# A change to a kernel

A Trainium2 kernel in Tile. Each change is traced through the code before it is run; then its result is given, and at the end why.

## The inputs

From the reference program:

~~~python
D_MODEL = 1024
BATCH = 1
SEQ = 256
DEPTH = 2
CHUNK = 64
N_META = 16
META_PAD = CHUNK - N_META
HEAD_DIM = 64
A_HEADS = 8
IDX_HEADS = 8
IDX_DIM = 64
DSA_MAX_K = 256
A_QBLK = 64
B_HEADS = 8
B_VDIM = 2 * HEAD_DIM
C_HEADS = 8
C_KV_HEADS = 2
C_WINDOW = 128
C_WIN_CHUNKS = C_WINDOW // CHUNK
D_WIDTH = 512
POOL_WINDOWS = (2, 4, 8, 16)
D_GROUP = D_WIDTH // len(POOL_WINDOWS)
D_FF = 2816
EPS = 1e-6
NEG = -1e30
EVEN_SIZES = ([A_HEADS * HEAD_DIM] * 3 + [IDX_HEADS * IDX_DIM, IDX_DIM, IDX_HEADS]
              + [B_HEADS * HEAD_DIM] * 2 + [B_HEADS * B_VDIM] * 2)
EVEN_IN = sum(EVEN_SIZES)
EVEN_OUT = A_HEADS * HEAD_DIM + B_HEADS * B_VDIM
ODD_SIZES = [C_HEADS * HEAD_DIM, C_KV_HEADS * HEAD_DIM, C_KV_HEADS * HEAD_DIM, D_WIDTH]
ODD_IN = sum(ODD_SIZES)
ODD_OUT = C_HEADS * HEAD_DIM + D_WIDTH
N_EVEN = (DEPTH + 1) // 2
N_ODD = DEPTH // 2
kernel_name = "hybrid_streaming_dsa_retention_swa_pool"
_drawn_inputs = setup_inputs
def setup_inputs(seed: int = 0) -> dict:
    key = jax.random.key(seed)
    ks = jax.random.split(key, 21)
    f32 = jnp.float32
    nrm = lambda k, shape, fan: jax.random.normal(k, shape, f32) * fan ** -0.5
    gain = lambda k, shape: 1.0 + 0.05 * jax.random.normal(k, shape, f32)
    return {
        "x": jax.random.normal(ks[0], (BATCH, SEQ, D_MODEL), f32),
        "meta_tokens": jax.random.normal(ks[1], (N_META, D_MODEL), f32),
        "ffn1_norm": gain(ks[2], (DEPTH, D_MODEL)),
        "ffn1_w_in": nrm(ks[3], (DEPTH, D_MODEL, 2 * D_FF), D_MODEL),
        "ffn1_w_out": nrm(ks[4], (DEPTH, D_FF, D_MODEL), D_FF),
        "mix_norm": gain(ks[5], (DEPTH, D_MODEL)),
        "ffn2_norm": gain(ks[6], (DEPTH, D_MODEL)),
        "ffn2_w_in": nrm(ks[7], (DEPTH, D_MODEL, 2 * D_FF), D_MODEL),
        "ffn2_w_out": nrm(ks[8], (DEPTH, D_FF, D_MODEL), D_FF),
        "ev_w_in": nrm(ks[9], (N_EVEN, D_MODEL, EVEN_IN), D_MODEL),
        "ev_a_q_norm": gain(ks[10], (N_EVEN, HEAD_DIM)),
        "ev_a_k_norm": gain(ks[11], (N_EVEN, HEAD_DIM)),
        "ev_w_out": nrm(ks[12], (N_EVEN, EVEN_OUT, D_MODEL), EVEN_OUT),
        "od_w_in": nrm(ks[13], (N_ODD, D_MODEL, ODD_IN), D_MODEL),
        "od_c_q_norm": gain(ks[14], (N_ODD, HEAD_DIM)),
        "od_c_k_norm": gain(ks[15], (N_ODD, HEAD_DIM)),
        "od_c_sinks": 0.5 * jax.random.normal(ks[16], (N_ODD, C_HEADS), f32),
        "od_d_mix": nrm(ks[17], (N_ODD, len(POOL_WINDOWS), D_GROUP, D_GROUP), D_GROUP),
        "od_d_scale": gain(ks[18], (N_ODD, D_WIDTH)),
        "od_w_out": nrm(ks[19], (N_ODD, ODD_OUT, D_MODEL), ODD_OUT),
    }
def setup_inputs(seed=0):
    import zlib
    import numpy as np
    out = dict(_drawn_inputs(seed))
    spreads = {}
    factors = {'ev_a_q_norm': 8.0,
     'ev_a_k_norm': 8.0,
     'od_c_q_norm': 8.0,
     'od_c_k_norm': 8.0,
     'od_c_sinks': 8.0,
     'od_d_scale': 3.092}
    for name, (base, spread) in spreads.items():
        noise = np.random.default_rng([zlib.crc32(name.encode()), seed]).standard_normal(out[name].shape)
        drawn = base * np.exp(spread * noise) if base else spread * noise
        out[name] = __import__('jax').numpy.asarray(drawn.astype(out[name].dtype))
    for name, factor in factors.items():
        out[name] = (out[name] * factor).astype(out[name].dtype)
    return out
~~~

## The kernel

This version passes the check below.

~~~python
import math
from contextlib import ExitStack
import numpy as np
import concourse.bass as bass
import concourse.tile as tile
from concourse import mybir
from concourse._compat import with_exitstack
F32 = mybir.dt.float32
F32R = mybir.dt.float32r
AF = mybir.ActivationFunctionType
OP = mybir.AluOpType
AX = mybir.AxisListType
D = 1024
T = 272
META = 16
SEQ = 256
KD = D // 128
FF = 2816
KF = FF // 128
EPS = 1e-6
NEG = -1e30
GONE = -3e38
EV_OFF = dict(aq=0, ak=512, av=1024, iq=1536, ik=2048, bq=2120, bk=2632, bv=3144, bg=4168)
OD_OFF = dict(cq=0, ck=512, cv=640, dx=768)
def _late_last_k(groups, kn, late):
    out = [(g, k) for g in groups[:late] for k in range(kn - 1)]
    out += [(g, kn - 1) for g in groups[:late]]
    out += [(g, k) for g in groups[late:] for k in range(kn)]
    return out
def order_ffn_in():
    return _late_last_k([(p, j) for j in range(KF) for p in range(2)], KD, 2)
def order_ffn_out():
    return [(m, k) for m in range(KD) for k in range(KF)]
EV_GROUPS = ([("ik", 0)] + [("iq", i) for i in range(4)] + [("ak", i) for i in range(4)]
             + [("aq", i) for i in range(4)] + [("av", i) for i in range(4)]
             + [("bk", i) for i in range(4)] + [("bq", i) for i in range(4)]
             + [("bg", i) for i in range(8)] + [("bv", i) for i in range(8)])
OD_GROUPS = ([("ck", 0), ("cv", 0)] + [("cq", i) for i in range(4)] + [("dx", i) for i in range(4)])
def order_ev_in():
    return _late_last_k(EV_GROUPS, KD, 2)
def order_od_in():
    return _late_last_k(OD_GROUPS, KD, 2)
def order_ev_out():
    a, b = range(4), range(4, 8)
    return ([(m, k) for m in a for k in range(4)] + [(m, k) for m in a for k in range(4, 11)]
            + [(m, 11) for m in a] + [(m, k) for m in b for k in range(12)])
def order_od_out():
    a, b = range(4), range(4, 8)
    return ([(m, k) for m in a for k in range(4, 8)] + [(m, k) for m in a for k in range(4)]
            + [(m, k) for m in b for k in (4, 5, 6, 7, 0, 1, 2, 3)])
PHASES = [("ffn_in", 0, 0), ("ffn_out", 0, 0), ("ev_in",), ("ev_out",), ("ffn_in", 1, 0), ("ffn_out", 1, 0),
          ("ffn_in", 0, 1), ("ffn_out", 0, 1), ("od_in",), ("od_out",), ("ffn_in", 1, 1), ("ffn_out", 1, 1)]
ORDERS = dict(ffn_in=order_ffn_in, ffn_out=order_ffn_out, ev_in=order_ev_in, ev_out=order_ev_out,
              od_in=order_od_in, od_out=order_od_out)
UNIT = 8
N_UNITS = sum(len(ORDERS[p[0]]()) for p in PHASES) // UNIT
def chunk_units():
    sizes, left = [1, 1], N_UNITS - 2
    while left:
        n = min(2, left)
        sizes.append(n)
        left -= n
    return sizes
class Weights:
    RAW, RING, AHEAD = 3, 6, 4
    def __init__(self, nc, pool, w):
        self.nc, self.pool, self.w = nc, pool, w
        self.sizes = chunk_units()
        self.first = [sum(self.sizes[:i]) for i in range(len(self.sizes))]
        self.chunk_of = [c for c, n in enumerate(self.sizes) for _ in range(n)]
        self.raw, self.parts = {}, {}
        self.loaded = self.split_to = self.i = 0
    def load(self, upto):
        while self.loaded < min(upto, len(self.sizes)):
            c = self.loaded
            n = self.sizes[c] * UNIT * 128
            t = self.pool.tile([128, 2 * UNIT * 128], F32, tag="raw", name="raw", bufs=self.RAW)
            ap = bass.AP(tensor=self.w.tensor, offset=self.w.offset + self.first[c] * UNIT * 128 * 128,
                         ap=[[n, 128], [1, n]])
            self.nc.sync.dma_start(t[:, :n], ap)
            self.raw[c] = t
            self.loaded += 1
    def split(self, upto):
        while self.split_to < min(upto, N_UNITS):
            u = self.split_to
            c = self.chunk_of[u]
            self.load(c + 1)
            o = (u - self.first[c]) * UNIT * 128
            src = self.raw[c][:, o:o + UNIT * 128]
            hi = self.pool.tile([128, UNIT * 128], F32R, tag="whi", name="whi", bufs=self.RING)
            lo = self.pool.tile([128, UNIT * 128], F32R, tag="wlo", name="wlo", bufs=self.RING)
            self.nc.scalar.activation(hi, src, AF.Copy)
            self.nc.vector.tensor_tensor(lo, src, hi.bitcast(F32), op=OP.subtract)
            self.parts[u] = (hi, lo)
            self.parts.pop(u - self.RING, None)
            if u == self.first[c] + self.sizes[c] - 1:
                self.raw.pop(c)
            self.split_to += 1
            self.load(c + self.RAW)
    def next(self):
        u, j = divmod(self.i, UNIT)
        if j == 0:
            self.split(u + self.AHEAD)
        self.i += 1
        hi, lo = self.parts[u]
        s = slice(j * 128, (j + 1) * 128)
        return hi[:, s], lo[:, s]
class Trunk:
    def __init__(self, tc, ctx, a, out):
        self.tc, self.nc, self.a, self.out = tc, tc.nc, a, out
        self.keep = ctx.enter_context(tc.tile_pool(name="keep", bufs=1))
        self.psum = ctx.enter_context(tc.tile_pool(name="psum", bufs=4, space=bass.MemoryType.PSUM))
        self.ring = ctx.enter_context(tc.tile_pool(name="ring", bufs=1))
        ctx.enter_context(tc.manual_schedule())
        self.w = Weights(self.nc, self.ring, a["w"])
        self.clock = 0
        self.tasks = []
    def spawn(self, gen):
        self.tasks.append([self.clock, gen])
    def run_tasks(self):
        for t in list(self.tasks):
            while t[1] is not None and t[0] <= self.clock:
                try:
                    t[0] = self.clock + max(1, next(t[1]) or 1)
                except StopIteration:
                    t[1] = None
                    self.tasks.remove(t)
    def tick(self):
        self.clock += 1
        self.run_tasks()
    def drain(self, done=lambda: False):
        while self.tasks and not done():
            self.tick()
    def bank(self, tag):
        return self.psum.tile([128, 512], F32, tag="bank", name=tag, bufs=8)
    def mmw(self, ps, hi, lo, start, stop):
        mm = self.nc.tensor.matmul
        wh, wl = self.w.next()
        mm(ps, wh, hi, start=start, stop=False)
        mm(ps, wh, lo, start=False, stop=False)
        mm(ps, wl, hi, start=False, stop=stop)
        self.tick()
    def rsqrt(self, out, mean, on=None):
        nc = self.nc
        on = on or nc.vector
        n = [128, out.shape[-1]]
        r0 = self.keep.tile([128, T], F32, tag="rs0", name="rs0", bufs=2)[:, :n[1]]
        u = self.keep.tile([128, T], F32, tag="rs1", name="rs1", bufs=2)[:, :n[1]]
        nc.scalar.activation(r0, mean, AF.Abs_reciprocal_sqrt, bias=self.eps)
        nc.vector.scalar_tensor_tensor(u, mean, EPS, r0, op0=OP.add, op1=OP.mult)
        if on is nc.vector:
            on.scalar_tensor_tensor(u, u, -0.5, r0, op0=OP.mult, op1=OP.mult)
            on.scalar_tensor_tensor(out, u, 1.5, r0, op0=OP.add, op1=OP.mult)
        else:
            on.tensor_tensor(u, u, r0, op=OP.mult)
            on.tensor_scalar(u, u, -0.5, 1.5, op0=OP.mult, op1=OP.add)
            on.tensor_tensor(out, u, r0, op=OP.mult)
    def prep_x(self, m, norm, c):
        nc = self.nc
        g = self.par[:, norm * KD + m:norm * KD + m + 1]
        hi = self.keep.tile([128, T], F32R, tag="xhi", name="xhi", bufs=KD)
        lo = self.keep.tile([128, T], F32R, tag="xlo", name="xlo", bufs=KD)
        nc.scalar.activation(hi[:, c], self.h[m][:, c], AF.Copy, scale=g)
        nc.vector.scalar_tensor_tensor(lo[:, c], self.h[m][:, c], g, hi[:, c].bitcast(F32),
                                       op0=OP.mult, op1=OP.subtract)
        self.x[m] = (hi, lo)
    def finish(self, m, ps, coef, norm, c):
        nc = self.nc
        h = self.h[m][:, c]
        nc.vector.scalar_tensor_tensor(h, ps, coef, h, op0=OP.mult, op1=OP.add)
        if norm is None:
            nc.sync.dma_start(self.out[m * 128:(m + 1) * 128, :], h)
            return
        self.prep_x(m, norm, c)
        if m == 0:
            self.acc = self.keep.tile([128, T], F32, tag="acc", name="acc", bufs=2)
            nc.gpsimd.tensor_tensor(self.acc[:, c], h, h, op=OP.mult)
        else:
            sq = self.keep.tile([128, T], F32, tag="sq", name="sq", bufs=2)
            nc.gpsimd.tensor_tensor(sq[:, c], h, h, op=OP.mult)
            nc.gpsimd.tensor_tensor(self.acc[:, c], self.acc[:, c], sq[:, c], op=OP.add)
    def norm_r(self, c):
        n = c.stop - c.start
        ps = self.bank("sd")[:, :n]
        if self.acc is None:
            for m in range(KD):
                self.nc.tensor.matmul(ps, self.ones_d, self.sq0[m], start=(m == 0), stop=(m == KD - 1))
        else:
            self.nc.tensor.matmul(ps, self.ones_d, self.acc[:, c], start=True, stop=True)
        r = self.keep.tile([128, T], F32, tag="r", name="r", bufs=2)
        self.rsqrt(r[:, c], ps)
        self.r = r
    def start(self):
        nc, a, keep = self.nc, self.a, self.keep
        self.par = keep.tile([128, a["par"].shape[1]], F32, name="par")
        nc.scalar.dma_start(self.par, a["par"])
        hall = keep.tile([128, KD, T], F32, name="h")
        for s in (slice(0, 2), slice(2, 8)):
            nc.scalar.dma_start(hall[:, s, :], a["h0"][:, s, :])
        self.h = [hall[:, m, :] for m in range(KD)]
        self.w.load(Weights.RAW)
        self.ident = keep.tile([128, 128], F32, name="ident")
        nc.scalar.dma_start(self.ident, a["ident"])
        self.eps = keep.tile([128, 1], F32, name="eps")
        nc.vector.memset(self.eps, EPS)
        self.ones_d = keep.tile([128, 128], F32, name="ones_d")
        nc.gpsimd.memset(self.ones_d, 1.0 / D)
        self.ones_v = keep.tile([128, 128], F32, name="ones_v")
        nc.gpsimd.memset(self.ones_v, 1.0 / 128)
        self.ones_h = keep.tile([128, 128], F32, name="ones_h")
        nc.gpsimd.memset(self.ones_h, 0.0)
        for s in (slice(0, 64), slice(64, 128)):
            nc.gpsimd.memset(self.ones_h[s, s], 1.0 / 64)
        self.x, self.sq0, self.acc = {}, [], None
    def first_x(self, tmp):
        c = slice(0, T)
        for m in range(KD):
            self.prep_x(m, 0, c)
            sq = tmp.tile([128, T], F32, tag="sq0", name="sq0", bufs=KD)
            self.nc.gpsimd.tensor_tensor(sq, self.h[m], self.h[m], op=OP.mult)
            self.sq0.append(sq)
    def ffn(self, c, next_norm, first=False):
        nc = self.nc
        with ExitStack() as es:
            hp = es.enter_context(self.tc.tile_pool(name="ffn", bufs=1))
            if first:
                self.first_x(hp)
            hid, banks = {}, {}
            def act(j, pg, pu):
                r = self.r[:, c]
                gr = hp.tile([128, T], F32, tag="gr", name="gr", bufs=2)
                ur = hp.tile([128, T], F32, tag="ur", name="ur", bufs=2)
                nc.vector.tensor_tensor(gr[:, c], pg, r, op=OP.mult)
                nc.vector.tensor_tensor(ur[:, c], pu, r, op=OP.mult)
                nc.scalar.activation(gr[:, c], gr[:, c], AF.Silu)
                yield 2
                nc.vector.tensor_tensor(ur[:, c], gr[:, c], ur[:, c], op=OP.mult)
                hi = hp.tile([128, T], F32R, tag="hhi", name="hhi", bufs=KF)
                lo = hp.tile([128, T], F32R, tag="hlo", name="hlo", bufs=KF)
                nc.scalar.activation(hi[:, c], ur[:, c], AF.Copy)
                yield 2
                nc.vector.tensor_tensor(lo[:, c], ur[:, c], hi[:, c].bitcast(F32), op=OP.subtract)
                hid[j] = (hi, lo)
            n = c.stop - c.start
            done = {}
            for (p, j), k in order_ffn_in():
                if (p, j) not in banks:
                    banks[p, j] = self.bank("mm")[:, :n]
                hi, lo = self.x[k]
                d = done[p, j] = done.get((p, j), 0) + 1
                self.mmw(banks[p, j], hi[:, c], lo[:, c], d == 1, d == KD)
                if p == 1 and d == KD:
                    if j == 0:
                        self.norm_r(c)
                    self.spawn(act(j, banks.pop((0, j)), banks.pop((1, j))))
            for m, k in order_ffn_out():
                if k == 0:
                    ps = self.bank("mm")[:, :n]
                while k not in hid:
                    self.tick()
                hi, lo = hid[k]
                self.mmw(ps, hi[:, c], lo[:, c], k == 0, k == KF - 1)
                if k == KF - 1:
                    self.finish(m, ps, 0.5, next_norm, c)
            self.drain()
    def evac(self, ps, pool, tag, bufs, c=slice(0, T)):
        t = pool.tile([128, T], F32, tag=tag, name=tag, bufs=bufs)
        self.nc.vector.tensor_tensor(t[:, c], ps, self.r[:, c], op=OP.mult)
        return t
    def head_norm(self, raw, gain, pool, tag, bufs, put, c=slice(0, T)):
        nc = self.nc
        sq = pool.tile([128, T], F32, tag="hn_sq", name="hn_sq", bufs=2)[:, c]
        nc.scalar.activation(sq, raw[:, c], AF.Square)
        yield 9
        ps = self.bank("sd")[:, :c.stop - c.start]
        nc.tensor.matmul(ps, self.ones_h, sq, start=True, stop=True)
        rr = pool.tile([128, T], F32, tag="hn_r", name="hn_r", bufs=2)[:, c]
        self.rsqrt(rr, ps, nc.gpsimd)
        yield 6
        t = pool.tile([128, T], F32, tag=tag, name=tag, bufs=bufs)
        nc.vector.scalar_tensor_tensor(t[:, c], raw[:, c], gain, rr, op0=OP.mult, op1=OP.mult)
        put(t)
    def to_tokens(self, raw, put):
        nc = self.nc
        yield 2
        ps = self.bank("sd")
        for i, n in ((0, 128), (1, 128), (2, 16)):
            nc.tensor.transpose(ps[:n, i * 128:(i + 1) * 128], raw[:, i * 128:i * 128 + n], self.ident)
        yield 1
        put(ps)
    def attend(self, pool, st, t, i, qT, kT, v_cols, bias, yhi, ylo, sink=None):
        nc = self.nc
        q0, nk = (META, 144) if t == 0 else (META + 128, T)
        s = pool.tile([128, 2, T], F32, tag="at_s", name="at_s", bufs=2)
        sm = pool.tile([128, 8], F32, tag="at_m", name="at_m", bufs=3)
        mx, neg, tot, inv = (sm[:, 2 * a:2 * a + 2] for a in range(4))
        pss = []
        for p in range(2):
            b = slice(64 * p, 64 * p + 64)
            ps = self.bank("sd")[:, :nk]
            nc.tensor.matmul(ps, qT[b, q0:q0 + 128], kT[b, :nk], start=True, stop=True)
            pss.append(ps)
        for p in range(2):
            nc.vector.tensor_tensor_reduce(s[:, p, :nk], pss[p], bias, 1.0, GONE, OP.add, OP.max, mx[:, p:p + 1])
        if sink is not None:
            nc.vector.tensor_tensor(mx, mx, sink, op=OP.max)
        nc.vector.tensor_scalar(neg, mx, -1.0, None, op0=OP.mult)
        yield 1
        for p in range(2):
            nc.scalar.activation(s[:, p, :nk], s[:, p, :nk], AF.Exp, bias=neg[:, p:p + 1],
                                 accum_out=tot[:, p:p + 1])
        if sink is not None:
            for p in range(2):
                nc.scalar.activation(mx[:, p:p + 1], sink[:, p:p + 1], AF.Exp, bias=neg[:, p:p + 1])
        yield 2
        if sink is not None:
            nc.vector.tensor_tensor(tot, tot, mx, op=OP.add)
        nc.vector.reciprocal(inv, tot)
        for p in range(2):
            nc.vector.tensor_scalar(s[:, p, :nk], s[:, p, :nk], inv[:, p:p + 1], None, op0=OP.mult)
        yield 3
        kts = [(0, 128), (1, nk - 128)] if t == 0 else [(0, 128), (1, 128), (2, 16)]
        pts = []
        for p in range(2):
            ps = self.bank("sd")
            for kt, n in kts:
                nc.tensor.transpose(ps[:n, kt * 128:(kt + 1) * 128], s[:, p, kt * 128:kt * 128 + n], self.ident)
            pt = pool.tile([128, 3 * 128], F32, tag="at_p", name="at_p", bufs=3)
            full = (len(kts) - 1) * 128
            nc.scalar.copy(pt[:, :full], ps[:, :full])
            nc.vector.tensor_copy(pt[:16, full:full + 128], ps[:16, full:full + 128])
            pts.append(pt)
        yield 4
        ps = self.bank("sd")[:, :128]
        for p in range(2):
            b = slice(64 * p, 64 * p + 64)
            for kt, n in kts:
                nc.tensor.matmul(ps[b, :], v_cols(kt, n, p), pts[p][:n, kt * 128:(kt + 1) * 128],
                                 start=(kt == 0), stop=(kt == len(kts) - 1))
        nc.scalar.activation(yhi[:, q0:q0 + 128], ps, AF.Copy)
        yield 1
        nc.vector.tensor_tensor(ylo[:, q0:q0 + 128], ps, yhi[:, q0:q0 + 128].bitcast(F32), op=OP.subtract)
        st["att"] += 1
    def even(self, next_norm):
        nc, a, c = self.nc, self.a, slice(0, T)
        with ExitStack() as es:
            mp = es.enter_context(self.tc.tile_pool(name="ev", bufs=1))
            tag = "ev_t"
            NB = 44
            msk = mp.tile([128, 144 + T], F32, name="msk")
            nc.gpsimd.dma_start(msk, a["adm"])
            adm = (msk[:, :144], msk[:, 144:])
            cau = mp.tile([128, T], F32, name="cau")
            nc.gpsimd.dma_start(cau, a["causal"])
            gq8 = mp.tile([128, 1], F32, name="gq8")
            nc.vector.tensor_scalar(gq8, self.par[:, 48:49], 0.125, None, op0=OP.mult)
            gk = self.par[:, 49:50]
            vA = mp.tile([128, 3, 512], F32, name="vA")
            st = dict(att=0, ret=0, vA=0, iq=0, silu=0)
            got = {n: {} for n in ("iq", "ak", "aq", "bk", "bq", "bg", "y")}
            for i in range(12):
                got["y"][i] = None
            def y_tile(i):
                if got["y"][i] is None:
                    hi = mp.tile([128, T], F32R, tag=tag, name="yhi", bufs=NB)
                    lo = mp.tile([128, T], F32R, tag=tag, name="ylo", bufs=NB)
                    got["y"][i] = (hi, lo)
                return got["y"][i]
            def put_vA(i):
                def put(ps):
                    s = slice(i * 128, (i + 1) * 128)
                    nc.scalar.copy(vA[:, 0:2, s], ps[:, :256].rearrange("p (t d) -> p t d", t=2))
                    nc.vector.tensor_copy(vA[:16, 2, s], ps[:16, 256:384])
                    st["vA"] += 1
                return put
            bias = []
            def indexer():
                ikw, ik2 = st["ikw"], st["ik2"]
                iws, sc = [], []
                yield 8
                for t in range(2):
                    q0 = META + 128 * t
                    ps = self.bank("sd")[:, :128]
                    nc.tensor.transpose(ps, ikw[:, q0:q0 + 128], self.ident)
                    iw = mp.tile([128, 8], F32, tag="iw", name="iw", bufs=2)
                    nc.vector.tensor_scalar(iw, ps[:, 64:72], float(8 ** -0.5 * 64 ** -0.5), None, op0=OP.mult)
                    iws.append(iw)
                    sc.append(mp.tile([128, T], F32, tag="isc", name="isc", bufs=2))
                    yield 1
                for hd in range(8):
                    while hd // 2 not in got["iq"]:
                        yield 1
                    b = slice(64 * (hd % 2), 64 * (hd % 2) + 64)
                    kk = ikw if hd % 2 == 0 else ik2
                    for t in range(2):
                        q0, nk = META + 128 * t, (144, T)[t]
                        ps = self.bank("sd")[:, :nk]
                        nc.tensor.matmul(ps, got["iq"][hd // 2][b, q0:q0 + 128], kk[b, :nk], start=True, stop=True)
                        rl = mp.tile([128, T], F32, tag="irl", name="irl", bufs=3)[:, :nk]
                        nc.scalar.activation(rl, ps, AF.Relu)
                        yield 2
                        prev = adm[t] if hd == 0 else sc[t][:, :nk]
                        nc.vector.scalar_tensor_tensor(sc[t][:, :nk], rl, iws[t][:, hd:hd + 1], prev,
                                                       op0=OP.mult, op1=OP.add)
                m8 = [mp.tile([128, 8], F32, tag="m8", name="m8", bufs=2) for _ in range(2)]
                for rd in range(8):
                    for t in range(2):
                        nc.vector.max(m8[t], sc[t][:, :(144, T)[t]])
                    yield 2
                    for t in range(2):
                        v = sc[t][:, :(144, T)[t]]
                        nc.vector.match_replace(v, m8[t], v, GONE)
                    yield 3
                for t in range(2):
                    v = sc[t][:, :(144, T)[t]]
                    nc.vector.tensor_scalar(v, v, -2e38, NEG, op0=OP.is_ge, op1=OP.mult)
                    bias.append(v)
            def meta_attend():
                n = META
                s = mp.tile([n, 8, n], F32, tag="ms", name="ms", bufs=1)
                sm = mp.tile([n, 3, 8], F32, tag="msm", name="msm", bufs=1)
                for p in range(2):
                    ps = self.bank("sd")[:n, :4 * n]
                    b = slice(64 * p, 64 * p + 64)
                    for i in range(4):
                        nc.tensor.matmul(ps[:, i * n:(i + 1) * n], got["aq"][i][b, :n], got["ak"][i][b, :n],
                                         start=True, stop=True)
                    h = slice(4 * p, 4 * p + 4)
                    ps3 = ps.rearrange("p (h k) -> p h k", h=4)
                    nc.vector.tensor_reduce(sm[:, 0, h], ps3, AX.X, OP.max)
                    nc.vector.tensor_tensor(s[:, h], ps3, sm[:, 0, h].to_broadcast([n, 4, n]), op=OP.subtract)
                nc.scalar.activation(s, s, AF.Exp)
                yield 5
                nc.vector.tensor_reduce(sm[:, 1], s, AX.X, OP.add)
                nc.vector.reciprocal(sm[:, 2], sm[:, 1])
                nc.vector.tensor_tensor(s, s, sm[:, 2].to_broadcast([n, 8, n]), op=OP.mult)
                yield 5
                ps = self.bank("sd")[:n, :8 * n]
                for hd in range(8):
                    nc.tensor.transpose(ps[:, hd * n:(hd + 1) * n], s[:, hd, :], self.ident[:n, :n])
                pt = mp.tile([n, 8 * n], F32, tag="mpt", name="mpt", bufs=1)
                nc.vector.tensor_copy(pt, ps)
                yield 5
                ps = self.bank("sd")
                for p in range(2):
                    for i in range(4):
                        hd, j = 2 * i + p, 4 * p + i
                        nc.tensor.matmul(ps[64 * p:64 * p + 64, i * n:(i + 1) * n], vA[:n, 0, hd * 64:(hd + 1) * 64],
                                         pt[:, j * n:(j + 1) * n], start=True, stop=True)
                for i in range(4):
                    hi, lo = y_tile(i)
                    v = ps[:, i * n:(i + 1) * n]
                    nc.scalar.activation(hi[:, :n], v, AF.Copy)
                    nc.vector.tensor_tensor(lo[:, :n], v, hi[:, :n].bitcast(F32), op=OP.subtract)
                st["att"] += 1
            def attention():
                while len(got["ak"]) < 4 or len(got["aq"]) < 4 or st["vA"] < 4:
                    yield 1
                self.spawn(meta_attend())
                while len(bias) < 2:
                    yield 1
                for t in range(2):
                    for i in range(4):
                        hi, lo = y_tile(i)
                        self.spawn(self.attend(
                            mp, st, t, i, got["aq"][i], got["ak"][i],
                            lambda kt, n, p, i=i: vA[:n, kt, (2 * i + p) * 64:(2 * i + p + 1) * 64],
                            bias[t], hi, lo))
                        yield (5, 8)[t]
            def rope(name, i, raw):
                tab = mp.tile([128, 2, T], F32, tag="tab", name="tab", bufs=3)
                nc.sync.dma_start(tab, a["tab"][:, 4 * (name == "bk") + i])
                sw = mp.tile([128, T], F32, tag="sw", name="sw", bufs=3)
                for q in range(4):
                    d = (q ^ 1) * 32
                    nc.sync.dma_start(sw[d:d + 32, :], raw[q * 32:(q + 1) * 32, :])
                t = mp.tile([128, T], F32, tag=tag, name=tag, bufs=NB)
                yield 10
                nc.gpsimd.tensor_tensor(t, raw, tab[:, 0], op=OP.mult)
                nc.gpsimd.tensor_tensor(sw, sw, tab[:, 1], op=OP.mult)
                nc.gpsimd.tensor_tensor(t, t, sw, op=OP.add)
                got[name][i] = t
            def retain(hd, raw):
                vb = mp.tile([128, 3, 128], F32, tag="vb", name="vb", bufs=2)
                yield 2
                ps = self.bank("sd")
                for i, n in ((0, 128), (1, 128), (2, 16)):
                    nc.tensor.transpose(ps[:n, i * 128:(i + 1) * 128], raw[:, i * 128:i * 128 + n], self.ident)
                nc.scalar.copy(vb[:, 0:2, :], ps[:, :256].rearrange("p (t d) -> p t d", t=2))
                nc.vector.tensor_copy(vb[:16, 2, :], ps[:16, 256:384])
                yield 1
                b = slice(64 * (hd % 2), 64 * (hd % 2) + 64)
                q, k = got["bq"][hd // 2], got["bk"][hd // 2]
                p1, p2 = self.bank("sd"), self.bank("sd")
                nc.tensor.matmul(p1[:, :T], k[b, 0:128], q[b, 0:T], start=True, stop=True)
                nc.tensor.matmul(p2[:, :144], k[b, 128:256], q[b, 128:T], start=True, stop=True)
                nc.tensor.matmul(p2[:16, 144:160], k[b, 256:T], q[b, 256:T], start=True, stop=True)
                s1 = mp.tile([128, T], F32, tag="rt1", name="rt1", bufs=2)
                s2 = mp.tile([128, 160], F32, tag="rt2", name="rt2", bufs=2)
                nc.vector.tensor_tensor(s1, p1[:, :T], cau, op=OP.mult)
                nc.vector.tensor_tensor(s2[:, :144], p2[:, :144], cau[:, :144], op=OP.mult)
                nc.vector.tensor_tensor(s2[:16, 144:160], p2[:16, 144:160], cau[:16, :16], op=OP.mult)
                yield 6
                y = self.bank("sd")[:, :T]
                nc.tensor.matmul(y, vb[:, 0, :], s1, start=True, stop=False)
                nc.tensor.matmul(y[:, 128:T], vb[:, 1, :], s2[:, :144], start=False, stop=False)
                nc.tensor.matmul(y[:, 256:T], vb[:16, 2, :], s2[:16, 144:160], start=False, stop=True)
                sq = mp.tile([128, T], F32, tag="hn_sq", name="hn_sq", bufs=2)
                nc.scalar.activation(sq, y, AF.Square)
                yield 5
                ps = self.bank("sd")[:, :T]
                nc.tensor.matmul(ps, self.ones_v, sq, start=True, stop=True)
                rr = mp.tile([128, T], F32, tag="hn_r", name="hn_r", bufs=2)
                self.rsqrt(rr, ps, nc.gpsimd)
                nc.gpsimd.tensor_tensor(rr, rr, got["bg"][hd], op=OP.mult)
                yield 6
                hi, lo = y_tile(4 + hd)
                yg = mp.tile([128, T], F32, tag="ryg", name="ryg", bufs=2)
                nc.vector.tensor_tensor(yg, y, rr, op=OP.mult)
                nc.scalar.activation(hi, yg, AF.Copy)
                yield 1
                nc.vector.tensor_tensor(lo, yg, hi.bitcast(F32), op=OP.subtract)
                st["ret"] += 1
            banks, done = {}, {}
            for (name, i), k in order_ev_in():
                g = (name, i)
                if g not in banks:
                    banks[g] = self.bank("mm")[:, :T]
                hi, lo = self.x[k]
                d = done[g] = done.get(g, 0) + 1
                self.mmw(banks[g], hi, lo, d == 1, d == KD)
                if d < KD:
                    continue
                if g == ("ik", 0):
                    self.norm_r(c)
                ps = banks.pop(g)
                raw = self.evac(ps, mp, tag, NB)
                if name == "ik":
                    st["ikw"] = raw
                    st["ik2"] = mp.tile([128, T], F32, name="ik2")
                    nc.vector.tensor_copy(st["ik2"][64:128, :], raw[0:64, :])
                    self.spawn(indexer())
                elif name == "iq":
                    got["iq"][i] = raw
                elif name in ("ak", "aq"):
                    self.spawn(self.head_norm(raw, gk if name == "ak" else gq8, mp, tag, NB,
                                              lambda t, n=name, i=i: got[n].__setitem__(i, t)))
                elif name == "av":
                    self.spawn(self.to_tokens(raw, put_vA(i)))
                    if i == 3:
                        self.spawn(attention())
                elif name in ("bk", "bq"):
                    self.spawn(rope(name, i, raw))
                elif name == "bg":
                    got["bg"][i] = raw
                else:
                    if not st["silu"]:
                        st["silu"] = 1
                        for n in range(8):
                            nc.scalar.activation(got["bg"][n], got["bg"][n], AF.Silu)
                    self.spawn(retain(i, raw))
            def ready(k):
                return st["att"] >= 9 if k < 4 else st["ret"] >= k - 3
            banks, done = {}, {}
            for m, k in order_ev_out():
                while not ready(k):
                    self.tick()
                if m not in banks:
                    banks[m] = self.bank("mm")[:, :T]
                hi, lo = got["y"][k]
                d = done[m] = done.get(m, 0) + 1
                self.mmw(banks[m], hi, lo, d == 1, d == 12)
                if d == 12:
                    self.finish(m, banks.pop(m), 1.0, next_norm, c)
            self.drain()
    def odd(self, next_norm):
        nc, a = self.nc, self.a
        c, cx = slice(0, T), slice(META, T)
        with ExitStack() as es:
            mp = es.enter_context(self.tc.tile_pool(name="od", bufs=1))
            tag, NB = "od_t", 20
            msk = mp.tile([128, 144 + T], F32, name="omsk")
            nc.gpsimd.dma_start(msk, a["oadm"])
            bias = (msk[:, :144], msk[:, 144:])
            dmix = mp.tile([128, 4, 128], F32, name="dmix")
            nc.gpsimd.dma_start(dmix, a["dmix"])
            gq8 = mp.tile([128, 1], F32, name="ogq8")
            nc.vector.tensor_scalar(gq8, self.par[:, 50:51], 0.125, None, op0=OP.mult)
            gk = self.par[:, 51:52]
            sinks = self.par[:, 56:64]
            vC = mp.tile([128, 3, 128], F32, name="vC")
            st = dict(att=0, vC=0)
            got = {n: {} for n in ("ck", "cq", "dx")}
            ys = []
            for i in range(8):
                ys.append((mp.tile([128, T], F32R, tag="oyhi", name="oyhi", bufs=8),
                           mp.tile([128, T], F32R, tag="oylo", name="oylo", bufs=8)))
            def put_vC(ps):
                nc.scalar.copy(vC[:, 0:2, :], ps[:, :256].rearrange("p (t d) -> p t d", t=2))
                nc.vector.tensor_copy(vC[:16, 2, :], ps[:16, 256:384])
                st["vC"] = 1
            def attention():
                for i in range(4):
                    while i not in got["cq"] or not got["ck"] or not st["vC"]:
                        yield 1
                    for t in range(2):
                        self.spawn(self.attend(
                            mp, st, t, i, got["cq"][i], got["ck"][0],
                            lambda kt, n, p: vC[:n, kt, p * 64:(p + 1) * 64],
                            bias[t], ys[i][0], ys[i][1], sinks[:, 2 * i:2 * i + 2]))
                        yield (5, 8)[t]
            def pool_mix(g, x):
                w, s, lo = 1, x, 0
                for lv in range(g + 1):
                    lo += w
                    n = mp.tile([128, T], F32, tag="pw", name="pw", bufs=4)
                    nc.gpsimd.tensor_tensor(n[:, lo:], s[:, lo:], s[:, lo - w:T - w], op=OP.add)
                    s, w = n, 2 * w
                yield 4 + 3 * g
                y = mp.tile([128, T], F32, tag="py", name="py", bufs=2)
                nc.vector.scalar_tensor_tensor(y[:, cx], s[:, cx], 1.0 / w, x[:, cx], op0=OP.mult, op1=OP.subtract)
                yield 1
                ps = self.bank("sd")[:, :SEQ]
                nc.tensor.matmul(ps, dmix[:, g, :], y[:, cx], start=True, stop=True)
                ds = self.par[:, 52 + g:53 + g]
                hi, lo_ = ys[4 + g]
                nc.scalar.activation(hi[:, cx], ps, AF.Copy, scale=ds)
                yield 1
                nc.vector.scalar_tensor_tensor(lo_[:, cx], ps, ds, hi[:, cx].bitcast(F32),
                                               op0=OP.mult, op1=OP.subtract)
                got["dx"][g] = 1
            banks, done = {}, {}
            for (name, i), k in order_od_in():
                g = (name, i)
                cc = cx if name == "cq" else c
                if g not in banks:
                    banks[g] = self.bank("mm")[:, :cc.stop - cc.start]
                hi, lo = self.x[k]
                d = done[g] = done.get(g, 0) + 1
                self.mmw(banks[g], hi[:, cc], lo[:, cc], d == 1, d == KD)
                if d < KD:
                    continue
                if g == ("ck", 0):
                    self.norm_r(c)
                ps = banks.pop(g)
                raw = self.evac(ps, mp, tag, NB, cc)
                if name in ("ck", "cq"):
                    self.spawn(self.head_norm(raw, gk if name == "ck" else gq8, mp, tag, NB,
                                              lambda t, n=name, i=i: got[n].__setitem__(i, t), cc))
                elif name == "cv":
                    self.spawn(self.to_tokens(raw, put_vC))
                    self.spawn(attention())
                else:
                    self.spawn(pool_mix(i, raw))
            banks, done = {}, {}
            for m, k in order_od_out():
                while (st["att"] < 2 * (k + 1)) if k < 4 else (k - 4 not in got["dx"]):
                    self.tick()
                if m not in banks:
                    banks[m] = self.bank("mm")[:, :SEQ]
                hi, lo = ys[k]
                d = done[m] = done.get(m, 0) + 1
                self.mmw(banks[m], hi[:, cx], lo[:, cx], d == 1, d == 8)
                if d == 8:
                    self.finish(m, banks.pop(m), 1.0, next_norm, cx)
            self.drain()
@with_exitstack
def trunk_kernel(ctx, tc, a, out):
    k = Trunk(tc, ctx, a, out)
    c, cx = slice(0, T), slice(META, T)
    k.start()
    k.ffn(c, 1, first=True)
    k.even(2)
    k.ffn(c, 3)
    k.ffn(c, 4)
    k.odd(5)
    k.ffn(cx, None)
def _pack_weights(inp):
    blocks = []
    for ph in PHASES:
        kind = ph[0]
        if kind.startswith("ffn"):
            w = inp[f"ffn{ph[1] + 1}_w_{kind[4:]}"][ph[2]]
        else:
            w = inp[kind.replace("_", "_w_")][0]
        for g, k in ORDERS[kind]():
            rows = w[k * 128:(k + 1) * 128]
            if kind == "ffn_in":
                p, j = g
                b = rows[:, p * FF + j * 128:p * FF + (j + 1) * 128]
            elif kind in ("ffn_out", "ev_out"):
                b = rows[:, g * 128:(g + 1) * 128]
            elif kind == "ev_in":
                o = EV_OFF[g[0]] + g[1] * 128
                if g[0] == "ik":
                    b = np.zeros((128, 128), w.dtype)
                    b[:, :72] = rows[:, o:o + 72]
                else:
                    b = rows[:, o:o + 128]
            elif kind == "od_in":
                if g[0] == "cq":
                    o = g[1] * 64
                    b = np.concatenate([rows[:, o:o + 64], rows[:, o + 256:o + 320]], axis=1)
                else:
                    o = OD_OFF[g[0]] + g[1] * 128
                    b = rows[:, o:o + 128]
            else:
                s = slice(g * 128, (g + 1) * 128)
                if k < 4:
                    b = np.concatenate([w[k * 64:k * 64 + 64, s], w[256 + k * 64:320 + k * 64, s]], axis=0)
                else:
                    b = rows[:, s]
            blocks.append(b)
    out = np.empty(len(blocks) * 128 * 128, blocks[0].dtype)
    o = i = 0
    for n in chunk_units():
        n *= UNIT
        dst = out[o * 16384:(o + n) * 16384].reshape(128, n, 128)
        for j in range(n):
            dst[:, j, :] = blocks[o + j]
        o += n
    return out
def _consts():
    pos = np.arange(T)
    inv = (np.float32(1.0) / (np.float32(10000.0) ** (np.arange(0, 64, 2, dtype=np.float32) / np.float32(64))))
    ang = (pos.astype(np.float32)[None, :] * inv.astype(np.float32)[:, None]).astype(np.float64)
    cos, sin = np.cos(ang), np.sin(ang)
    tab = np.zeros((128, 8, 2, T), np.float64)
    for h in range(8):
        lg = math.log1p(-2.0 ** (-5 - h))
        up, dn = np.exp(pos * lg), np.exp(-pos * lg) * 0.125
        i, b = h // 2, (h % 2) * 64
        for half, sign in ((0, -1.0), (32, 1.0)):
            r = slice(b + half, b + half + 32)
            tab[r, i, 0], tab[r, i, 1] = cos * up, sign * sin * up
            tab[r, 4 + i, 0], tab[r, 4 + i, 1] = cos * dn, sign * sin * dn
    adm = np.zeros((128, 144 + T), np.float32)
    adm[:64, 80:144] = NEG
    adm[:64, 144 + 208:] = NEG
    oadm = adm.copy()
    oadm[64:, 144 + 16:144 + 80] = NEG
    causal = (np.arange(T)[None, :] >= np.arange(128)[:, None]).astype(np.float32)
    return dict(tab=tab.astype(np.float32), adm=adm, oadm=oadm, causal=causal, ident=np.eye(128, dtype=np.float32))
def kernel(**inputs):
    import concourse.bacc as _bacc
    from concourse.bass_utils import run_bass_kernel_spmd as _run
    inp = {k: np.asarray(v) for k, v in inputs.items()}
    arrays = dict(w=_pack_weights(inp))
    h = np.concatenate([inp["meta_tokens"], inp["x"][0]], axis=0)
    arrays["h0"] = np.ascontiguousarray(h.T.reshape(KD, 128, T).transpose(1, 0, 2))
    par = np.zeros((128, 64), h.dtype)
    for n, (name, l) in enumerate((("ffn1_norm", 0), ("mix_norm", 0), ("ffn2_norm", 0),
                                   ("ffn1_norm", 1), ("mix_norm", 1), ("ffn2_norm", 1))):
        par[:, n * 8:(n + 1) * 8] = inp[name][l].reshape(8, 128).T
    for n, name in enumerate(("ev_a_q_norm", "ev_a_k_norm", "od_c_q_norm", "od_c_k_norm")):
        par[:64, 48 + n] = par[64:, 48 + n] = inp[name][0]
    par[:, 52:56] = inp["od_d_scale"][0].reshape(4, 128).T
    sk = inp["od_c_sinks"][0]
    for i in range(4):
        par[:, 56 + 2 * i] = sk[i]
        par[:, 57 + 2 * i] = sk[4 + i]
    arrays["par"] = par
    arrays["dmix"] = np.ascontiguousarray(inp["od_d_mix"][0].transpose(1, 0, 2))
    arrays.update(_consts())
    nc = _bacc.Bacc("TRN2", target_bir_lowering=False, num_devices=1)
    aps, feed = {}, {}
    for name, v in arrays.items():
        feed[f"in_{name}"] = v
        aps[name] = nc.dram_tensor(f"in_{name}", v.shape, mybir.dt.from_np(v.dtype), kind="ExternalInput").ap()
    out = nc.dram_tensor("out_0", (D, SEQ), F32, kind="ExternalOutput").ap()
    with tile.TileContext(nc) as tc:
        trunk_kernel(tc, aps, out)
    r = _run(nc, [feed], core_ids=[0])
    return np.ascontiguousarray(r.results[0]["out_0"].T)[None]
~~~

## The check

Each version is built for the chip and then run in the instruction-level simulator with its race detector on. The run must end, and the outputs must be finite and agree with the reference within bounds. A version can fail by a data race, a semaphore race, a deadlock, NaN or inf, wrong values, a read of memory that it has not written, or a refusal by the build. The simulator fills memory that was never written with NaN and refuses most reads of bytes that still belong to an earlier tile. Tile gives a tile its slot at its first write; tiles of one tag take their slots in the order in which the code first writes them, while other ready work may be reordered; a deadlock over slots is found when the kernel is built.

## Change 1, to the kernel above

~~~diff
--- before.py
+++ after.py
@@ -53,6 +53,7 @@
 ORDERS = dict(ffn_in=order_ffn_in, ffn_out=order_ffn_out, ev_in=order_ev_in, ev_out=order_ev_out,
               od_in=order_od_in, od_out=order_od_out)
 UNIT = 8
+POOL_UNITS = set(range(70, 107, 3))
 N_UNITS = sum(len(ORDERS[p[0]]()) for p in PHASES) // UNIT
 def chunk_units():
     sizes, left = [1, 1], N_UNITS - 2
@@ -89,8 +90,15 @@
             src = self.raw[c][:, o:o + UNIT * 128]
             hi = self.pool.tile([128, UNIT * 128], F32R, tag="whi", name="whi", bufs=self.RING)
             lo = self.pool.tile([128, UNIT * 128], F32R, tag="wlo", name="wlo", bufs=self.RING)
-            self.nc.scalar.activation(hi, src, AF.Copy)
-            self.nc.vector.tensor_tensor(lo, src, hi.bitcast(F32), op=OP.subtract)
+            eng = self.nc.gpsimd if u in POOL_UNITS else self.nc.vector
+            if u == 0:
+                h = UNIT * 64
+                for s in (slice(0, h), slice(h, 2 * h)):
+                    self.nc.scalar.activation(hi[:, s], src[:, s], AF.Copy)
+                    eng.tensor_tensor(lo[:, s], src[:, s], hi[:, s].bitcast(F32), op=OP.subtract)
+            else:
+                self.nc.scalar.activation(hi, src, AF.Copy)
+                eng.tensor_tensor(lo, src, hi.bitcast(F32), op=OP.subtract)
             self.parts[u] = (hi, lo)
             self.parts.pop(u - self.RING, None)
             if u == self.first[c] + self.sizes[c] - 1:
@@ -155,12 +163,15 @@
             on.tensor_tensor(u, u, r0, op=OP.mult)
             on.tensor_scalar(u, u, -0.5, 1.5, op0=OP.mult, op1=OP.add)
             on.tensor_tensor(out, u, r0, op=OP.mult)
-    def prep_x(self, m, norm, c):
+    def prep_x(self, m, norm, c, on_pool=False):
         nc = self.nc
         g = self.par[:, norm * KD + m:norm * KD + m + 1]
         hi = self.keep.tile([128, T], F32R, tag="xhi", name="xhi", bufs=KD)
         lo = self.keep.tile([128, T], F32R, tag="xlo", name="xlo", bufs=KD)
-        nc.scalar.activation(hi[:, c], self.h[m][:, c], AF.Copy, scale=g)
+        if on_pool:
+            nc.gpsimd.tensor_scalar(hi[:, c], self.h[m][:, c], g, None, op0=OP.mult)
+        else:
+            nc.scalar.activation(hi[:, c], self.h[m][:, c], AF.Copy, scale=g)
         nc.vector.scalar_tensor_tensor(lo[:, c], self.h[m][:, c], g, hi[:, c].bitcast(F32),
                                        op0=OP.mult, op1=OP.subtract)
         self.x[m] = (hi, lo)
@@ -182,20 +193,18 @@
     def norm_r(self, c):
         n = c.stop - c.start
         ps = self.bank("sd")[:, :n]
-        if self.acc is None:
-            for m in range(KD):
-                self.nc.tensor.matmul(ps, self.ones_d, self.sq0[m], start=(m == 0), stop=(m == KD - 1))
-        else:
-            self.nc.tensor.matmul(ps, self.ones_d, self.acc[:, c], start=True, stop=True)
+        self.nc.tensor.matmul(ps, self.ones_d, self.acc[:, c], start=True, stop=True)
         r = self.keep.tile([128, T], F32, tag="r", name="r", bufs=2)
         self.rsqrt(r[:, c], ps)
         self.r = r
     def start(self):
         nc, a, keep = self.nc, self.a, self.keep
+        hall = keep.tile([128, KD, T], F32, name="h")
         self.par = keep.tile([128, a["par"].shape[1]], F32, name="par")
+        nc.scalar.dma_start(hall[:, 0:1, :], a["h0"][:, 0:1, :])
         nc.scalar.dma_start(self.par, a["par"])
-        hall = keep.tile([128, KD, T], F32, name="h")
-        for s in (slice(0, 2), slice(2, 8)):
+        self.w.load(1)
+        for s in (slice(1, 4), slice(4, 8)):
             nc.scalar.dma_start(hall[:, s, :], a["h0"][:, s, :])
         self.h = [hall[:, m, :] for m in range(KD)]
         self.w.load(Weights.RAW)
@@ -211,22 +220,35 @@
         nc.gpsimd.memset(self.ones_h, 0.0)
         for s in (slice(0, 64), slice(64, 128)):
             nc.gpsimd.memset(self.ones_h[s, s], 1.0 / 64)
-        self.x, self.sq0, self.acc = {}, [], None
-    def first_x(self, tmp):
-        c = slice(0, T)
+        self.x, self.acc, self.r = {}, None, None
+    def first_x(self):
+        nc, c = self.nc, slice(0, T)
         for m in range(KD):
-            self.prep_x(m, 0, c)
-            sq = tmp.tile([128, T], F32, tag="sq0", name="sq0", bufs=KD)
-            self.nc.gpsimd.tensor_tensor(sq, self.h[m], self.h[m], op=OP.mult)
-            self.sq0.append(sq)
+            self.prep_x(m, 0, c, on_pool=m > 0)
+            if m in (1, 3):
+                self.w.split((m + 1) // 2)
+        def squares():
+            yield 2
+            for m in range(KD):
+                sq = self.keep.tile([128, T], F32, tag="acc" if m == 0 else "sq", name="sq", bufs=2)
+                nc.scalar.activation(sq, self.h[m], AF.Square)
+                if m == 0:
+                    self.acc = sq
+                else:
+                    nc.gpsimd.tensor_tensor(self.acc, self.acc, sq, op=OP.add)
+                yield 2
+        self.spawn(squares())
     def ffn(self, c, next_norm, first=False):
         nc = self.nc
         with ExitStack() as es:
             hp = es.enter_context(self.tc.tile_pool(name="ffn", bufs=1))
             if first:
-                self.first_x(hp)
+                self.first_x()
+            self.r = None
             hid, banks = {}, {}
             def act(j, pg, pu):
+                while self.r is None:
+                    yield 1
                 r = self.r[:, c]
                 gr = hp.tile([128, T], F32, tag="gr", name="gr", bufs=2)
                 ur = hp.tile([128, T], F32, tag="ur", name="ur", bufs=2)
@@ -250,7 +272,7 @@
                 d = done[p, j] = done.get((p, j), 0) + 1
                 self.mmw(banks[p, j], hi[:, c], lo[:, c], d == 1, d == KD)
                 if p == 1 and d == KD:
-                    if j == 0:
+                    if j == (2 if first else 0):
                         self.norm_r(c)
                     self.spawn(act(j, banks.pop((0, j)), banks.pop((1, j))))
             for m, k in order_ffn_out():
~~~

### Trace

1. Inventory, in diff order.
- `POOL_UNITS` = 70, 73, ..., 106. The `lo` subtraction of those weight units goes to GpSimd; tags `raw`, `whi`, `wlo`.
- Unit 0 is split into two column halves, 0:512 and 512:1024.
- `prep_x` gains `on_pool`: `hi` (F32R, tag `xhi`) comes from a GpSimd `tensor_scalar`.
- `norm_r` loses the `sq0` branch and always reads `self.acc`.
- `start` reorders the loads: h slices 0:1, 1:4, 4:8, `par` in between, weight chunk 0 early.
- `first_x` uses the pool for m > 0, splits units 0 and 1 early, and spawns `squares()` on tags `acc` and `sq` (2 slots each).
- `ffn` sets `self.r = None`, `act` polls it, and `norm_r` is called at j == 2 in the first ffn.

2. Weight units. ffn1 layer 0 takes 352/8 + 176/8 = 66 units, and ev_in takes 41 groups of 8 blocks, units 66 to 106. The pool units therefore lie in ev_in. Operands `src`, `hi`, `lo` are all in SBUF, so the rule against GpSimd in PSUM (the Trainium skill, PSUM page) is not touched. The write of `lo` precedes `self.parts[u] = (hi, lo)` in code, and Tile makes its readers wait. For unit 0 the slices 0:512 and 512:1024 cover all 1024 columns, and each subtraction follows its own `activation`. Nothing is left unwritten.

3. Early splits. m = 1 calls `split(1)`: u = 0, c = 0, `load(1)` is already done, then `load(3)`. m = 3 calls `split(2)`: u = 1, c = 1, then `load(4)`; chunk 3 takes the `raw` slot of chunk 0, whose only readers were already issued. The first `next()` calls `split(4)` and does units 2 and 3. Four units in a ring of six fit.

4. `prep_x` on the pool. Is g legal? It is a [128,1] fp32 slice of `par` in SBUF, and `hi` and h are in SBUF. `par` is loaded before use. The output is F32R and `lo` subtracts what `hi` holds, so whichever rounding is applied is compensated as far as `lo` reaches. How the pool rounds to F32R is not stated by the Trainium skill; this stays a small risk for precision or for a build check.

5. Loads of h. Slices 0:1, 1:4, 4:8 cover all eight blocks. `self.h` is set before `first_x`. This closes.

6. `squares()`. Spawned at clock 0, it runs at tick 1 (`yield 2`), then m = 0 at tick 3, m = 1 at 5, ..., m = 7 at 17. `norm_r` comes after 6 groups of 8, at clock 48. `self.acc` is then complete. For `sq`, m = 3 needs the slot of m = 1, whose reader, the pool add, was issued at tick 5, so the wait points backwards in code. The second `acc` slot goes to `finish(0)`. These are sound.

7. PSUM banks up to j = 2. The groups (0,0),(1,0),(0,1),(1,1),(0,2),(1,2) hold six banks because no `act` has read any. `norm_r` takes the seventh and (0,3) the eighth. The ninth, (1,3), needs one of these banks to be free again. The reader of the bank of (0,0) is in `act(0)`, which should run at the tick after the first block of (0,3), that is, seven blocks before (1,3) begins. On banks alone the order holds.

8. Now the SBUF tags inside `act`: how many start together when `self.r` appears? The tasks by hand:
- act(0) is spawned at clock 16 and polls at each tick with `yield 1`.
- act(1) is spawned at clock 32 and polls likewise.
- The last block of (1,2) ticks to clock 48. Both see None, and their wake time becomes 49.
- `self.norm_r(c)` sets `self.r`; `self.spawn(act(2, ...))` enters with wake time 48.
- The first block of (0,3) ticks to 49. `run_tasks` walks the list: act(0), act(1), act(2) all satisfy `t[0] <= self.clock`.

9. What each issues at tick 49:
- act(0): first write of gr#0 and ur#0, then Silu, `yield 2`, wake 51.
- act(1): gr#1, ur#1, wake 51.
- act(2): gr#2, ur#2.
Both tags have `bufs=2`. The write of gr#2, `nc.vector.tensor_tensor(gr[:, c], pg, r, op=OP.mult)`, needs the slot of gr#0. The last reader of gr#0 is `nc.vector.tensor_tensor(ur[:, c], gr[:, c], ur[:, c], op=OP.mult)` in act(0)'s second stage, issued at tick 51. It is later in code and on the same VectorE queue. ur#0 lives longer still: it is read by the `hi` activation at 51 and the `lo` subtraction at 53.

10. Can the later read overtake? The pools are used under `tc.manual_schedule()`, and the kernel builds its own order with ticks, so code order is taken as queue order; the ScalarE/VectorE queues are strict FIFO according to the Trainium skill (TensorE page). gr#2's write waits for gr#0's release, and the release waits for an instruction behind that write. This is a cycle. Before the change the acts began 16 ticks apart and each was finished with its tiles after 4, so at most one set was live; now three sets are live on two slots.

11. Other uses of the poll. In later ffns `j == 0` calls `norm_r` before the first spawn, so each act starts at once and spacing stays at 16 ticks. `self.r = None` there follows a `drain()` of the previous phase, so no old task reads it. The fault lies only in the first ffn, and it is unconditional.

12. Weighing. The slot cycle on `gr` and `ur` occurs at tick 49 of the first phase on every build, and slot deadlocks are found at build time. The F32R output of the pool is a much smaller doubt. The remaining escape is a scheduler that lifts act(0)'s later VectorE read above act(2)'s write despite the manual schedule. The forecast is a deadlock over the two `gr` slots.

Verdict before the run: it deadlocks (chance of passing: 8 in 100).

### Result

The version deadlocked.

~~~text
DeadlockException: Deadlock detected!
Tile gr_373 (needed by I-375, InstTensorTensor from kernel.py::255) is waiting for a slot of tag 'gr' (without tag= or offset=, a tile's tag is its name) of pool 'ffn' (bufs=2); all of that tag's slots are held by gr_363, gr_368.
Tile raw_489 (needed by I-490, InstDMACopy from kernel.py::81) is waiting for a slot of tag 'raw' (without tag= or offset=, a tile's tag is its name) of pool 'ring' (bufs=3); all of that tag's slots are held by raw_260, raw_320, raw_419.
If the tiles on a line above must be live at the same time, raise bufs= for their tag or give some of them another tag.
  line 793, in kernel: with tile.TileContext(nc) as tc:
~~~

## Trying a fix

Steps 8 to 10 found this. `gr_363`, `gr_368` and `gr_373` belong to act(0), act(1) and act(2), all released at tick 49 onto `bufs=2`. I-375 is act(2)'s first write; the wait of `raw_489` likely follows behind it. `ur` needs the same third slot.

~~~diff
--- before.py
+++ after.py
@@ -251,6 +251,6 @@
                     yield 1
                 r = self.r[:, c]
-                gr = hp.tile([128, T], F32, tag="gr", name="gr", bufs=2)
-                ur = hp.tile([128, T], F32, tag="ur", name="ur", bufs=2)
+                gr = hp.tile([128, T], F32, tag="gr", name="gr", bufs=3)
+                ur = hp.tile([128, T], F32, tag="ur", name="ur", bufs=3)
                 nc.vector.tensor_tensor(gr[:, c], pg, r, op=OP.mult)
                 nc.vector.tensor_tensor(ur[:, c], pu, r, op=OP.mult)
~~~

Exactly three acts start in the sweep at tick 49, so three slots of each tag hold them; act(3) starts at clock 64, after all three have finished at 53. The two extra tiles cost 2176 bytes per partition, less than the eight removed `sq0` tiles. Banks peak at eight and are read at tick 49. What remains is the Pool's untested F32R output in `prep_x` and in the weight units, which the deadlock may have hidden. Chance of passing: 86 in 100.

The patched version passed the check.

The run confirms that three slots each for `gr` and `ur` break the cycle, and that no other fault stops the check; the patched version was not run on a chip. The patch cures the fault for the check, adds no order, keeps the late `norm_r`, and gives up one SBUF slot per tag. The poll in `act` could be staggered instead. "act(3) starts at clock 64" is off: it is spawned there and enters at tick 65.

## Why change 1 failed

The deciding rule is from the code and the build message: a tile's first write waits until every use of the earlier tile in its slot is done, so none of those uses may itself wait, by queue order or by data, behind that write. Under `manual_schedule()` VectorE keeps code order, so the write cannot wait for a read behind it. Before the change, `norm_r` ran before the first spawn and the spacing of the acts protected the two slots. A third slot removes the wait.

On a chip. The build stops while the instructions are being ordered, so no program exists and nothing reaches a chip.

The trace in hindsight. The forecast was right, by the right cause. Steps 8 to 10 decided it, and a recount confirms them, as it does units 66 to 106 for ev_in and the squares at ticks 3 to 17.

Step 10 took code order as queue order from `manual_schedule()`, whose code is not printed; the message supports it, which removes the escape left open in step 12. The doubt in step 4 about the F32R output of a Pool `tensor_scalar` is settled for the checker, since the patched version keeps that line and passes; its accuracy on a chip is not run.

To carry over. When a change makes spawned tasks wait on one shared event, count how many wake in the same sweep and compare it with `bufs` of each tag they first write, noting whether the uses that free a slot come later on the same queue or wait behind that write in some other way.
